# A change to a kernel

A Trainium2 kernel in raw Bass. Each change is traced through the code before it is run; then its result is given, and at the end why.

## The inputs

From the reference program:

~~~python
D_MODEL = 1024
BATCH = 1
SEQ = 256
DEPTH = 2
MIX_WIDTH = D_MODEL
ATTN_HEADS = 8
HEAD_DIM = 64
ATTN_WIDTH = ATTN_HEADS * HEAD_DIM
DILATED_PATTERNS = ((128, 1), (512, 4), (2048, 16))
QUERY_BLOCK = 128
ROPE_THETA = 500000.0
ROPE_DIM = HEAD_DIM // 4
POOL_WINDOWS = (2, 4, 8, 16)
POOL_GROUPS = len(POOL_WINDOWS)
POOL_WIDTH = MIX_WIDTH - ATTN_WIDTH
POOL_GROUP_DIM = POOL_WIDTH // POOL_GROUPS
AB_IN_WIDTH = 3 * ATTN_WIDTH + POOL_WIDTH
SGU_CHUNK = 128
SGU_GROUPS = 8
SGU_WIDTH = MIX_WIDTH
SGU_GROUP_DIM = SGU_WIDTH // SGU_GROUPS
PEER_HEADS = 8
PEER_N_KEYS = 128
PEER_EXPERTS = PEER_N_KEYS * PEER_N_KEYS
PEER_TOPK = 16
PEER_QUERY_DIM = 256
PEER_HALF_DIM = PEER_QUERY_DIM // 2
PEER_TOKEN_BLOCK = 512
N_EVEN = (DEPTH + 1) // 2
N_ODD = DEPTH // 2
RMS_EPS = 1e-6
NEG_INF = -1e30
kernel_name = "hybrid_dilated_pool_sgu_peer_encoder"
_drawn_inputs = setup_inputs
def setup_inputs(seed: int = 0) -> dict:
    key = jax.random.key(seed)
    ks = jax.random.split(key, 20)
    f32 = jnp.float32
    def nrm(k, shape, scale):
        return jax.random.normal(k, shape, f32) * scale
    return {
        "x": nrm(ks[0], (BATCH, SEQ, D_MODEL), 1.0),
        "norm_mix": 1.0 + nrm(ks[1], (DEPTH, D_MODEL), 0.02),
        "norm_ffn": 1.0 + nrm(ks[2], (DEPTH, D_MODEL), 0.02),
        "norm_final": 1.0 + nrm(ks[3], (D_MODEL,), 0.02),
        "ab_w_in": nrm(ks[4], (N_EVEN, D_MODEL, AB_IN_WIDTH), D_MODEL ** -0.5),
        "ab_w_out": nrm(ks[5], (N_EVEN, MIX_WIDTH, D_MODEL), MIX_WIDTH ** -0.5),
        "pool_w": nrm(ks[6], (N_EVEN, POOL_GROUPS, POOL_GROUP_DIM, POOL_GROUP_DIM), POOL_GROUP_DIM ** -0.5),
        "pool_scale": 1.0 + nrm(ks[7], (N_EVEN, POOL_WIDTH), 0.02),
        "c_w_in": nrm(ks[8], (N_ODD, D_MODEL, 2 * SGU_WIDTH), D_MODEL ** -0.5),
        "c_norm": 1.0 + nrm(ks[9], (N_ODD, SGU_WIDTH), 0.02),
        "c_w_s": nrm(ks[10], (N_ODD, SGU_GROUPS, SGU_CHUNK, SGU_CHUNK), SGU_CHUNK ** -0.5),
        "c_b_s": 1.0 + nrm(ks[11], (N_ODD, SGU_GROUPS, SGU_CHUNK), 0.02),
        "c_w_out": nrm(ks[12], (N_ODD, SGU_WIDTH, D_MODEL), SGU_WIDTH ** -0.5),
        "peer_w_q": nrm(ks[13], (DEPTH, D_MODEL, PEER_HEADS * PEER_QUERY_DIM), D_MODEL ** -0.5),
        "peer_sub_keys": nrm(ks[14], (DEPTH, PEER_HEADS, 2, PEER_N_KEYS, PEER_HALF_DIM), PEER_HALF_DIM ** -0.5),
        "peer_w_down": nrm(ks[15], (DEPTH, PEER_EXPERTS, D_MODEL), D_MODEL ** -0.5),
        "peer_w_up": nrm(ks[16], (DEPTH, PEER_EXPERTS, D_MODEL), PEER_HEADS ** -0.5),
    }
def setup_inputs(seed=0):
    import zlib
    import numpy as np
    out = dict(_drawn_inputs(seed))
    spreads = {}
    factors = {}
    for name, (base, spread) in spreads.items():
        noise = np.random.default_rng([zlib.crc32(name.encode()), seed]).standard_normal(out[name].shape)
        drawn = base * np.exp(spread * noise) if base else spread * noise
        out[name] = __import__('jax').numpy.asarray(drawn.astype(out[name].dtype))
    for name, factor in factors.items():
        out[name] = (out[name] * factor).astype(out[name].dtype)
    return out
~~~

## The kernel

This version passes the check below. Parts that the changes do not touch are left out, as marked.

~~~python
from contextlib import ExitStack
import numpy as np
import concourse.bass as bass
from concourse import mybir
F32 = mybir.dt.float32
F32R = mybir.dt.float32r
I32 = mybir.dt.int32
U32 = mybir.dt.uint32
ALU = mybir.AluOpType
ACT = mybir.ActivationFunctionType
AX = mybir.AxisListType
P = 128
LAYERS = 2
SEQ = 256
TILES = SEQ // P
DM = 1024
DC = DM // P
# ... lines 18 to 20 left out
HALF = DM // 2
# ... lines 22 to 27 left out
GROUPS = 8
RH = 8
HALVES = 2 * RH
KEYS = 128
TOPK = 16
# ... lines 33 to 35 left out
BLOCKS = KEYS
# ... lines 37 to 39 left out
TOK = 4
SPARSE = 64
MORE = 32
DENSE_FROM = SPARSE + MORE
DENSE = SEQ - DENSE_FROM
PARTS = P // MORE
PICKS = RH * TOPK // 2
EXPERTS = KEYS * KEYS
# ... lines 48 to 53 left out
ROWS = PICKS + MORE
GATHERS = 2 * ROWS
# ... lines 56 to 63 left out
IDS_AT = 77
TAKE_AT = 26
PIECES, PIECE_AT = 4, (18, 21, 24, 26)
MORE_AT, MORE_TAKE_AT, MORE_GATES_AT = 28, 33, 40
# ... lines 68 to 70 left out
SLOTS = len(DOWN_BANKS)
G_TO = G_FROM + TGROUPS
ONES_FROM, ROWS_AT, ONES = 12, 8, 432
# ... lines 74 to 79 left out
def row_of(n):
    if SPARSE_FIRST <= n < EARLY:
        return True, n - SPARSE_FIRST
    if n >= ROWS - MORE_LAST:
# ... lines 84 to 90 stand in the diff
    filled, last, uses = [0] * RING, [None] * RING, []
    for n in range(LAYERS * GATHERS):
        q = n % GATHERS
# ... lines 94 to 96 left out
        last[slot] = n
    return uses
UP_RAW = 16
UP_CYCLES = (BLOCKS - UP_RAW) // UP_RAW
LAST_FROM, TURNED = BLOCKS - UP_RAW // 2, 4
FIRST_FILLS, RAW_FILLS = UP_CYCLES + 2, UP_CYCLES
# ... lines 103 to 108 stand in the diff
POOLED_FIRST = ((0, 1), (1, 1), (0, 0), (1, 0))
LAST_ORDER = ((BY_TILE, POOLED_FIRST, BY_HALF), (BY_TILE, BY_HALF, BY_HALF))
# ... lines 111 to 116 left out
WS_AT = 2048
# ... lines 118 to 131 left out
GF_AT = 13312
EXTRA_AT, EXTRA_SOON = 4608, 4
assert EXTRA_AT + EXTRA_SOON * DM <= QT_AT and EXTRA_AT + EXTRA * DM <= G_FROM * DENSE
assert all(WIDE + DOWN_RAW + k <= (EXTRA_AT + k * DM) // DENSE for k in range(EXTRA))
RING_AT = BLOCKS * DENSE
SC_AT = (RING_AT, RING_AT - HALVES * KEYS - (24 + RH) * CAND)
# ... lines 138 to 143 stand in the diff
assert HN_AT + DM <= SCALES_AT and SCALES_AT + DENSE + TILES * P <= BLOCKS * SEQ and FIRST_SCALES <= DENSE_FROM
UPT_AT = 14336
# ... lines 146 to 150 left out
assert BS_AT + GROUPS <= SMALL_FREE_AT * DENSE and GF_AT + DM <= GF_FREE_AT * DENSE
ONES_PIECES = -(-(SC_AT[1] - G_FROM * DENSE) // ONES)
assert ONES_FROM + RAW + ONES_PIECES < IDS_AT
# ... lines 154 to 160 stand in the diff
            return ctx.enter_context(nc.sbuf_tensor(name, shape, dt))
        def sem(name):
            return ctx.enter_context(nc.semaphore(name))
        arena = sb("arena", [P, BLOCKS * SEQ], F32)
        xs = sb("xs", [P, TILES, DM], F32)
        ret = sb("ret", [P, DC * SEQ], F32)
# ... lines 167 to 182 left out
        ident = consts[:, 0:P]
        gam = consts[:, P:].rearrange("p (n c) -> p n c", c=DC)
        iota = sb("iota", [P, P], F32)
# ... lines 186 to 189 left out
        primed = sb("primed", [P, 1], F32)
        rinv = sb("rinv", [P, 3, TILES], F32)
        rtmp = sb("rtmp", [P, TILES], F32)
# ... lines 193 to 199 stand in the diff
            v = arena[:, start:start + size]
            if len(dims) == 1:
                return v
            names = "abcd"[:len(dims)]
            return v.rearrange(f"p ({' '.join(names)}) -> p {' '.join(names)}",
                               **{k: d for k, d in zip(names, dims)})
        H = at(0, BLOCKS, DENSE)
# ... lines 207 to 214 left out
        poolm = at(POOLM_AT, TILES, len(WINDOWS), SEQ)
        pooledT = at(POOLED_AT, len(WINDOWS), SEQ)
        ws = at(WS_AT, GROUPS, P)
# ... lines 218 to 225 stand in the diff
        scores = [at(SC_AT[t], HALVES * KEYS) for t in range(TILES)]
        tops = TILES * HALVES * TOPK
# ... lines 228 to 234 left out
        gff = at(GF_AT, DM)
# ... lines 236 to 239 left out
        up_pairs = [low_rows[:, :, :], operand_rows[:, :, :],
                    at(RING_AT + UP_RING * DM, 2, DM), spare[:, :, :],
                    raw[:, 0:2, :], raw[:, 2:4, :], w_raw[:, 0:2, :], w_raw[:, 2:4, :]]
        def up_raw(j):
# ... lines 244 to 249 stand in the diff
        more_index = ret[:, IDX_AT + PICKS:IDX_AT + ROWS].bitcast(U32)
        row_hid, more_hid = ret[:, HID_AT:HID_AT + PICKS], ret[:, HID_AT + PICKS:HID_AT + ROWS]
        both_hid = ret[:, HID_AT:HID_AT + ROWS]
# ... lines 253 to 260 stand in the diff
        def tile_psum(t, k):
            return ps[:, 2 * k + 1 - t, :]
        i1T, i2T, gT = ret[:, 0:SEQ], ret[:, SEQ:2 * SEQ], ret[:, 2 * SEQ:3 * SEQ]
        best = ret[:, BEST_AT:BEST_AT + TILES * P].rearrange("p (t h k) -> p t h k", t=TILES, h=RH)
        cif = ret[:, CIF_AT:CIF_AT + TILES * P].rearrange("p (t n) -> p t n", t=TILES)
        idf = ret[:, IDF_AT:IDF_AT + TILES * P].rearrange("p (t n) -> p t n", t=TILES)
# ... lines 267 to 285 left out
        consts_loaded, tabs_loaded = sem("consts_loaded"), sem("tabs_loaded")
# ... lines 287 to 292 left out
        up_full = [sem(f"up_full{p}") for p in range(UP_PAIRS)]
# ... lines 294 to 309 left out
        q_summed, qT_sb, sc_psum, sc_sb = sem("q_summed"), sem("qT_sb"), sem("sc_psum"), sem("sc_sb")
        best_done, gexp_done, idg_done, idg_psum = (
# ... lines 312 to 318 stand in the diff
        hid_done = sem("hid_done")
        up_summed, upT_zero, upT_done, tiles_psum = sem("up_summed"), sem("upT_zero"), sem("upT_done"), sem("tiles_psum")
        hT_done = sem("hT_done")
        oh1_pool, oh1_equal, oh1_act, oh2_done = sem("oh1_pool"), sem("oh1_equal"), sem("oh1_act"), sem("oh2_done")
        g_mm, gmul_done = sem("g_mm"), sem("gmul_done")
# ... lines 324 to 330 stand in the diff
                for j in range(slots):
                    body(i * slots + j, j)
# ... lines 333 to 356 left out
        def _(sp):
            for l in range(LAYERS):
# ... lines 359 to 362 left out
                if l == 0:
                    for s in range(RAW):
                        if s < 2:
                            ks = slice(s * HALF, (s + 1) * HALF)
                            sp.dma_start(xs[:, :, ks], x_d[:, :, ks]).then_inc(x_loaded[s], 16)
                        sp.dma_start(raw[:, s, :], wm_d[l, s]).then_inc(raw_full[s], 16)
                    sp.dma_start(tab, tab_d).then_inc(tabs_loaded, 16)
                    sp.dma_start(pscale[:, :], pscale_d).then_inc(tabs_loaded, 16)
                    sp.dma_start(iota[:, :], iota_d).then_inc(tabs_loaded, 16)
                def load_mix(b, s):
                    load(wm_d, b, wlo_pool, l * MIX_BLOCKS + b - RAW + 1, s)
# ... lines 374 to 380 stand in the diff
                    sp.dma_start(poolw, poolw_d).then_inc(pool_tabs_loaded, 16)
                else:
                    sp.wait_ge(w_used, l * LAYER)
                    sp.dma_start(ws, ws_d).then_inc(sgu_loaded, 16)
                    sp.dma_start(bs, bs_d).then_inc(sgu_loaded, 16)
                    sp.dma_start(cnorm, cnorm_d).then_inc(sgu_loaded, 16)
                blocks(sp, load_mix, 3 * RAW, 5 * RAW)
                sp.dma_start(gff, gff_d[l]).then_inc(gff_loaded, 16)
                blocks(sp, load_mix, 5 * RAW, 6 * RAW)
                sp.dma_start(subk, subk_d[l]).then_inc(subk_loaded, 16)
                blocks(sp, load_mix, 6 * RAW, 8 * RAW)
                sp.wait_ge(w_used, l * LAYER + Q_FROM)
                def load_extra(b, k):
                    sp.dma_start(extra[k], wd_d[l, b]).then_inc(extra_full[k], 16)
# ... lines 395 to 469 left out
            for t, k in ((0, 0), (1, 0), (1, 1)):
                ks = slice(k * HALF, (k + 1) * HALF)
                if t == 0:
                    sp.wait_ge(scaled_act, k + 1)
                else:
                    sp.wait_ge(hn_done, TILES * LAYERS + k + 1)
                sp.dma_start(out_d[:, t, ks], hn[:, t, ks]).then_inc(out_stored, 16)
            sp.wait_ge(out_stored, 16 * QUARTERS)
        @block.gpsimd
        def _(pool):
            for l in range(LAYERS):
# ... lines 481 to 489 left out
                def gather(q):
                    s, _, last = uses[q + l * GATHERS]
                    if last is not None:
                        pool.wait_ge(row_used, last + 1)
                    if IN_FLIGHT <= q < ROWS:
                        slot, filled, _ = uses[q - IN_FLIGHT + l * GATHERS]
                        pool.wait_ge(row_full[slot], 16 * (filled + 1))
# ... lines 497 to 503 stand in the diff
                    nc.gpsimd.indirect_dma_start(
                        ring[s], None, table, bass.IndirectOffsetOnAxis(ap=index, axis=0)
                    ).then_inc(row_full[s], 16)
                for b in range(MIX_BLOCKS):
                    if b == Q_FROM + 5:
                        pool.wait_ge(gff_loaded, 16 * (l + 1))
                        pool.wait_ge(hn_done, TILES * (l + 1))
                        nc.gpsimd.tensor_tensor(gff, gff, hn[:, 0, :], ALU.mult).then_inc(hng_done, 1)
                    low_part(b, b % RAW, first=l == 0 and b < WLO)
                def build_first(g):
                    if g > 1:
                        pool.wait_ge(g_mm, g - 1 + l * TGROUPS)
                    for k in range(POOL_TOK):
                        t = token_of(g) + k
                        nc.gpsimd.tensor_scalar(oh1g[:, g % 2, k, :], iota[:, :], i1T[:, t:t + 1], gT[:, t:t + 1],
                                                ALU.is_equal, ALU.mult).then_inc(oh1_pool, 1)
# ... lines 520 to 533 left out
            for k in range(2):
                ks = slice(k * HALF, (k + 1) * HALF)
# ... lines 536 to 539 left out
        def _(act):
# ... lines 541 to 546 left out
            def norm_stats(src, junk, ready, base, order=((0, 0), (0, 1), (1, 0), (1, 1))):
                norms[0] += 1
                for i, (t, k) in enumerate(order):
                    ks = slice(k * HALF, (k + 1) * HALF)
# ... lines 551 to 577 left out
            for l in range(LAYERS):
# ... lines 579 to 685 left out
                def take_queries(f):
                    for i in range(4 * f, 4 * f + 4):
# ... lines 688 to 691 left out
                        nc.scalar.activation(qT[:, 2 * i:2 * i + 2, :],
                                             ps[:, i, :].rearrange("p (c t) -> p c t", t=SEQ),
                                             ACT.Copy).then_inc(qT_sb, 1)
# ... lines 695 to 701 left out
                for i in range(8):
                    act.wait_ge(sc_psum, 8 * l + i + 1)
                    nc.scalar.activation(scores[i // 4][:, i % 4 * 512:(i % 4 + 1) * 512], ps[:, i, :], ACT.Copy,
                                         scale=rinv[:, 2, i // 4:i // 4 + 1]).then_inc(sc_sb, 1)
# ... lines 706 to 708 left out
                def activate_hidden(b):
                    act.wait_ge(w_used, b + 1 + l * LAYER + MIX_BLOCKS)
                    part = down_psum(b % SLOTS)
# ... lines 712 to 718 stand in the diff
                    nc.scalar.activation(arena[:, first:first + size],
                                         ident[:, 0:1].to_broadcast([P, size]), ACT.Copy, scale=0.0,
                                         bias=1.0).then_inc(ones_done, 1)
                def take_picks(i):
                    act.wait_ge(pair_found, PIECES * l + i + 1)
                    for half in range(2):
                        here, size = slice(half * SPARSE, (half + 1) * SPARSE), PICKS // PIECES
                        first = half * PICKS + i * size
                        nc.scalar.activation(row_index[here, i * size:(i + 1) * size],
                                             idf[0:SPARSE, 0, first:first + size], ACT.Copy,
                                             bias=float(l * EXPERTS)).then_inc(picks_taken, 1)
                def take_gates():
                    act.wait_ge(idg_done, TILES * l + 1)
                    for half in range(2):
# ... lines 733 to 741 stand in the diff
                        act.wait_ge(more_gates_sb, 16 * PARTS * (l + 1))
                    if g > 1:
                        act.wait_ge(g_mm, g - 1 + l * TGROUPS)
                    for k in range(TOK):
                        t = token_of(g) + k
                        nc.scalar.activation(oh2[:, g % 2, k, :], iota[:, :], ACT.Abs, scale=-1.0,
                                             bias=i2T[:, t:t + 1]).then_inc(oh2_far, 1)
# ... lines 749 to 754 left out
                    nc.scalar.activation(oh2[:, g % 2], oh2[:, g % 2], ACT.Relu, scale=-1.0,
                                         bias=1.0).then_inc(oh2_done, 1)
                def load_between(b):
                    n = b + DOWN_RAW
                    if MORE_GATES_AT <= n < ALONE_FROM and n % 2:
                        j = n % DOWN_RAW
                        nc.scalar.dma_start(down_raw[j], wd_d[l, n]).then_inc(down_arrival(j, l)[0], 16)
                    elif n >= BLOCKS and n % 4 == 3:
                        p = (n - BLOCKS + UP_RAW // 2) // 2
                        nc.scalar.dma_start(up_pair(p), wu_d[l, p]).then_inc(up_full[p], 16)
# ... lines 765 to 768 left out
                for b in range(RAW, BLOCKS):
# ... lines 770 to 774 left out
                    (take_hidden if b - 2 < G_FROM else activate_hidden)(b - 2)
# ... lines 776 to 781 stand in the diff
                        take_gates()
                    if b == MORE_TAKE_AT:
                        take_more_picks()
                    if b == IDS_AT:
                        act.wait_ge(idg_done, TILES * (l + 1))
                        late = BLOCKS * DENSE - SC_AT[1]
                        nc.scalar.activation(arena[:, SC_AT[1]:BLOCKS * DENSE], ident[:, 0:1].to_broadcast([P, late]),
                                             ACT.Copy, scale=0.0, bias=1.0).then_inc(ones_done, 1)
# ... lines 790 to 794 left out
                act.wait_ge(row_used, l * GATHERS + ROWS)
# ... lines 796 to 798 left out
                def load_up_between(q, p):
                    if p % 2:
# ... lines 801 to 807 stand in the diff
                nc.scalar.activation(upT[:, :, 0:DENSE_FROM],
                                     ident[:, 0:1].unsqueeze(1).to_broadcast([P, DC, DENSE_FROM]), ACT.Copy,
                                     scale=0.0).then_inc(upT_zero, 1)
                if l + 1 < LAYERS:
# ... lines 812 to 817 stand in the diff
            act.wait_ge(row_used, LAYERS * GATHERS)
            norm_stats(xs, vn, x_ready, 8 * LAYERS - 4, order=((1, 0), (0, 0), (1, 1), (0, 1)))
            act.wait_ge(rinv_done, norms[0])
            for k in range(2):
                part = hn[:, 0, k * HALF:(k + 1) * HALF]
                act.wait_ge(scaled_pool, k + 1)
                nc.scalar.activation(part, part, ACT.Copy, scale=rinv[:, 0, 0:1]).then_inc(scaled_act, 1)
            act.wait_ge(scaled_act, 2)
            nc.scalar.dma_start(out_d[:, 0, HALF:], hn[:, 0, HALF:]).then_inc(out_stored, 16)
        @block.tensor
        def _(pe):
            def mm(out, lhsT, rhs, start=True, stop=True, shared=False):
                return nc.tensor.matmul(out, lhsT, rhs, start=start, stop=stop, skip_group_check=shared)
# ... lines 831 to 869 left out
            for l in range(LAYERS):
# ... lines 871 to 975 left out
                for b in range(Q_BLOCKS):
# ... lines 977 to 993 left out
                    def add(m, w, part, start=False, stop=False):
# ... lines 995 to 1029 left out
                def down(b):
                    slot, block_in = b % SLOTS, down_slot(b)
                    pe.wait_ge(*down_arrival(b, l))
                    if b < SLOTS:
                        pe.wait_ge(sc_sb, 8 * l + DOWN_BANKS[slot] + 1)
                    elif b - SLOTS < G_FROM:
                        pe.wait_ge(h_done, b - SLOTS + 1 + l * G_FROM)
                    else:
                        pe.wait_ge(hmul_done, b - SLOTS + 1 - G_FROM + l * (BLOCKS - G_FROM))
                    out = down_psum(slot)
                    for c in range(DC):
                        last = mm(out, block_in[:, c * P:(c + 1) * P], hT[:, c, :], c == 0, c == DC - 1)
                    last.then_inc(w_used, 1)
                def token_gates(g):
# ... lines 1044 to 1046 left out
                    if g > 1:
                        pe.wait_ge(gmul_done, g - 1 + l * TGROUPS)
# ... lines 1049 to 1068 stand in the diff
                                        ret[:, BEST_AT + t * P:BEST_AT + (t + 1) * P], ident[:, :])
                for t in range(TILES):
                    last = nc.tensor.transpose(ps[:, 5, SEQ + t * P:SEQ + (t + 1) * P], idf[:, t, :],
# ... lines 1072 to 1080 left out
                pe.wait_ge(hmul_done, (l + 1) * (BLOCKS - G_FROM) - 2)
                def up_bank(b, g, w, first=False, stop=False):
                    for i, c in enumerate(UP_BANKS[g]):
                        last = mm(up_psum(g)[:, i, :], w[:, c * P:(c + 1) * P], block_of(b), first and i == 0, stop,
                                  shared=True)
# ... lines 1086 to 1092 left out
                for b in range(UP_RAW):
                    if b == 2:
                        pe.wait_ge(hmul_done, (l + 1) * (BLOCKS - G_FROM))
# ... lines 1096 to 1104 left out
                def turn_back(g):
                    pe.wait_ge(upT_done, l * len(UP_BANKS) + g + 1)
                    for c in UP_BANKS[g]:
                        k, o = c // (DC // 2), c % (DC // 2) * P
# ... lines 1109 to 1116 stand in the diff
                for b in range(BLOCKS - TURNED, BLOCKS):
                    pe.wait_ge(*last_up_arrival(b, l))
                for g in range(len(UP_BANKS)):
                    for b in range(BLOCKS - TURNED, BLOCKS):
                        last = up_bank(b, g, up_raw(b - LAST_FROM), stop=b == BLOCKS - 1)
                        if g == len(UP_BANKS) - 1 and b < BLOCKS - 1:
                            last.then_inc(w_used, 1)
# ... lines 1124 to 1136 stand in the diff
            steps = [0]
            norms = [0]
            def step(ins):
                steps[0] += 1
                return ins.then_inc(dve_step, 1)
            def settle():
                dve.wait_ge(dve_step, steps[0])
            def norm_scale(kind):
# ... lines 1145 to 1147 left out
                nc.vector.scalar_tensor_tensor(total[:, :], sumsq[:, 0, :], DM * EPS, sumsq[:, 1, :],
                                               ALU.add, ALU.add).then_inc(total_done, 1)
# ... lines 1150 to 1156 left out
                nc.vector.scalar_tensor_tensor(r, rtmp[:, :], 1.5 * DM ** 0.5, r, ALU.add,
                                               ALU.mult).then_inc(rinv_done, 1)
                dve.wait_ge(rinv_done, norms[0])
            def norm_tokens(l):
                norm_scale(2)
                for t in range(TILES):
                    nc.vector.tensor_scalar(scale_rows[:, t, :], ident, 0.0, rinv[:, 2, t:t + 1], ALU.mult,
                                            ALU.add).then_inc(scale_rows_done, 1)
                for k in range(2):
                    ks = slice(k * HALF, (k + 1) * HALF)
# ... lines 1167 to 1172 left out
                dve.wait_ge(hng_done, l + 1)
                for c in range(DC):
                    o = c % 2 * SEQ + DENSE_FROM
                    nc.vector.scalar_tensor_tensor(hT[:, c, :], ps[:, 4 + HALF_BANKS[c // 2], o:o + DENSE],
                                                   gam[:, 2 * l + 1, c:c + 1], scales, ALU.mult,
                                                   ALU.mult).then_inc(hT_done, 1)
            hh_seen = [0]
            def split_chunks(chunks, bank_of, scale):
                for i, c in enumerate(chunks):
# ... lines 1182 to 1185 left out
                    if scale is None:
                        ins = nc.vector.tensor_tensor(hl[:, c, :], src, hh[:, c, :].bitcast(F32), ALU.subtract)
                    else:
                        ins = nc.vector.scalar_tensor_tensor(hl[:, c, :], src, scale(c),
# ... lines 1190 to 1194 left out
            def add_quarter(t, k, bank):
                part = xs[:, t, k * HALF:(k + 1) * HALF]
                nc.vector.tensor_tensor(part, part, ps[:, bank + 2 * t + k, :], ALU.add).then_inc(x_ready, 1)
            nc.vector.memset(primed[:, :], 0.0).then_inc(primed_set, 1)
            dve.wait_ge(consts_loaded, 16)
            for l in range(LAYERS):
                near, far = 4 * l, 4 - 4 * l
# ... lines 1202 to 1208 stand in the diff
                        summed = ps[:, 2 * t:2 * t + 2, :].rearrange("p b (h d) -> p (b h) d", d=HD)
                        s1, s2 = summed[:, :, 0:ROT], summed[:, :, ROT:2 * ROT]
                        cos = tab[:, 0, t, :].unsqueeze(1).to_broadcast([P, 2 * HEADS, ROT])
# ... lines 1212 to 1224 left out
                        nc.vector.tensor_tensor(qk[:, :, ROT:2 * ROT], rot[:, 1], s1, ALU.add).then_inc(rot_done, 1)
# ... lines 1226 to 1230 left out
                    def weigh(h):
# ... lines 1232 to 1235 left out
                        nc.vector.reduce_max(rowmax[:, h, :], probs[:, h, :].rearrange(
                            "p (t k) -> p t k", k=SEQ), AX.X, negate=True).then_inc(nmax_done, 1)
# ... lines 1238 to 1268 left out
                else:
# ... lines 1270 to 1274 left out
                    for i in range(QUARTERS):
                        t, k = divmod(i, 2)
                        dve.wait_ge(sgu_psum, i + 1)
                        bias = bs[:, 4 * k:4 * k + 4].unsqueeze(2).to_broadcast([P, 4, P])
# ... lines 1279 to 1281 left out
                    for i, (t, k) in enumerate(LAST_ORDER[l][1]):
                        ks = slice(k * HALF, (k + 1) * HALF)
                        dve.wait_ge(proj_sb, 12 + i + 1)
                        nc.vector.tensor_tensor(u_sb[:, t, ks], u_sb[:, t, ks], ps[:, near + 2 * t + k, :],
                                                ALU.mult).then_inc(gated_done, 1)
# ... lines 1287 to 1296 left out
                def top16(rows, t):
                    for r in range(0, len(rows), 8):
                        some = rows[r:r + 8]
                        for half in (slice(0, 8), slice(8, 16)):
# ... lines 1301 to 1304 left out
                            for vals, top, pos in some:
                                step(nc.vector.max_index(pos[:, half], top[:, half], vals))
                            if half.start == 0:
                                settle()
# ... lines 1309 to 1326 stand in the diff
                def dots(first, last):
                    for q in range(first, last):
                        wait_row(q)
                        row = ring[uses[q + l * GATHERS][0]]
                        more, j = row_of(q)
                        nc.vector.scalar_tensor_tensor(
                            row, row, 1.0, more_rows if more else h_rows, ALU.mult, ALU.mult,
                            accum_out=(more_hid if more else row_hid)[:, j:j + 1]).then_inc(row_used, 1)
                early = [0]
# ... lines 1336 to 1342 stand in the diff
                for t in range(TILES):
                    dve.wait_ge(sc_sb, 8 * l + 4 * (t + 1))
# ... lines 1345 to 1349 left out
                    if t == 0:
                        dve.wait_ge(sc_sb, 8 * (l + 1))
                        dve.wait_ge(hng_done, l + 1)
# ... lines 1353 to 1417 left out
                def gate(g, hiddens):
# ... lines 1419 to 1421 left out
                    part, gates = H[:, :, g * TOK:(g + 1) * TOK], ps[:, 5 + g % 2, :].rearrange("p (t i) -> p i t", t=TOK)
                    nc.vector.tensor_tensor(part, part, gates, ALU.mult).then_inc(gmul_done, 1)
                def hidden(b, gates=TGROUPS):
                    dve.wait_ge(h_psum, b - G_FROM + 1 + hiddens_before)
                    dve.wait_ge(gmul_done, gates + gates_before)
                    part = block_of(b)
                    nc.vector.tensor_tensor(part, part, down_psum(b % SLOTS), ALU.mult).then_inc(hmul_done, 1)
                def axpy(n):
                    q = ROWS + n
                    wait_row(q)
                    more, j = up_row_of(n)
# ... lines 1433 to 1436 left out
                    else:
                        dve.wait_ge(row_used, q + l * GATHERS)
                        ins = nc.vector.scalar_tensor_tensor(out, row, coef[:, j:j + 1], out, ALU.mult, ALU.add)
                    ins.then_inc(row_used, 1)
# ... lines 1441 to 1462 left out
                dve.wait_ge(g_mm, (l + 1) * TGROUPS)
# ... lines 1464 to 1473 stand in the diff
            norm_scale(0)
            dve.wait_ge(gfin_loaded, 16)
            for k in range(2):
                ks = slice(k * HALF, (k + 1) * HALF)
                nc.vector.scalar_tensor_tensor(hn[:, 1, ks], xs[:, 1, ks], rinv[:, 0, 1:2], cnorm[:, ks],
                                               ALU.mult, ALU.mult).then_inc(hn_done, 1)
def shape_tables():
# ... lines 1481 to 1490 left out
    for g, win in enumerate(WINDOWS):
        for t in range(SEQ):
            lo, hi = max(t - win // 2, 0), min(t + win - win // 2, SEQ)
            poolm[lo:hi, g, t] = 1.0 / (hi - lo)
# ... lines 1495 to 1506 stand in the diff
    from concourse import mybir as _mybir
# ... lines 1508 to 1513 left out
    half = DM // 2
# ... lines 1515 to 1517 left out
    arrays = {
# ... lines 1519 to 1535 left out
        "gff": _np.broadcast_to(a["norm_ffn"][:, None, :], (LAYERS, P, DM)),
        "rows": a["peer_w_down"].reshape(LAYERS * EXPERTS, DM),
# ... lines 1538 to 1544 stand in the diff
        arr = _np.ascontiguousarray(arrays[name])
        feeds[f"in_{name}"] = arr
# ... lines 1547 to 1552 left out
~~~

## The check

Each version is built for the chip and then run in the instruction-level simulator with its race detector on. The run must end, and the outputs must be finite and agree with the reference within bounds. A version can fail by a data race, a semaphore race, a deadlock, NaN or inf, wrong values, a read of memory that it has not written, or a refusal by the build. The simulator fills memory that was never written with NaN and refuses most reads of bytes that still belong to an earlier tile.

## Change 1, to the kernel above

~~~diff
--- before.py
+++ after.py
@@ -84,7 +84,7 @@
         return True, n - PICKS
     return False, n if n < EARLY else n - MORE + MORE_LAST
 def up_row_of(n):
-    return (True, n - PICKS) if n >= PICKS else (False, n)
+    return (True, n) if n < MORE else (False, n - MORE)
 def token_of(g):
     return DENSE_FROM + g * TOK
 def ring_uses():
@@ -103,6 +103,9 @@
 UP_BANKS = ((0, 1, 2), (3, 4), (5, 6), (7,))
 PAIRS, UP_PAIRS, LAST_PAIR = BLOCKS // 2, UP_RAW // 2, LAST_FROM // 2
 UP_EARLY = 2
+PARTS_AT, LAST_PART_AT = 5, 6
+PARTS_ADDED, LAST_PART_ADDED = 66, 80
+assert PARTS == 4 and MORE * 2 == SPARSE
 RING_PAIR, SPARE_PAIR, RAW_PAIRS = 2, 3, UP_PAIRS // 2
 BY_TILE = ((0, 0), (0, 1), (1, 0), (1, 1))
 BY_HALF = ((0, 0), (1, 0), (0, 1), (1, 1))
@@ -138,6 +141,7 @@
 EQ_AT = SC_AT[1] + HALVES * KEYS
 CD_AT = EQ_AT + 24 * CAND
 HT_AT = RING_AT + RING * DM
+assert HT_AT + 2 * DM <= BLOCKS * SEQ
 SCALES_AT, FIRST_SCALES = HT_AT + DC * DENSE, 96
 SCALE_PIECES = ((0, 0, DENSE_FROM, P), (P - DENSE_FROM, 1, 0, FIRST_SCALES - P + DENSE_FROM),
                 (SEQ, 1, FIRST_SCALES - P + DENSE_FROM, P))
@@ -154,7 +158,7 @@
 IDX_AT, HID_AT, GATE_AT = 768, 864, 960
 BEST_AT, CIF_AT, IDF_AT, CI_AT = 1024, 1280, 1536, 1792
 def build_trunk(nc, x_d, consts_d, gfin_d, tab_d, iota_d, lncount_d, poolm_d, poolw_d,
-                pscale_d, wm_d, ws_d, bs_d, cnorm_d, subk_d, wd_d, wu_d, gff_d, sel_d, rows_d, up_rows_d, out_d):
+                pscale_d, wm_d, ws_d, bs_d, cnorm_d, subk_d, wd_d, wu_d, gff_d, rows_d, up_rows_d, out_d):
     ctx = ExitStack()
     with ctx:
         def sb(name, shape, dt):
@@ -193,7 +197,6 @@
         stats = sb("stats", [P, 3, HEADS, TILES], F32)
         rowmax, rowsum, rowinv = stats[:, 0], stats[:, 1], stats[:, 2]
         gsum = sb("gsum", [P, 2 * TILES, RH], F32)
-        sel = sb("sel", [P, 4 * P + PARTS], F32)
         ps = ctx.enter_context(nc.psum_tensor("ps", [P, 8, 512], F32))
         def at(start, *dims):
             size = int(np.prod(dims))
@@ -218,8 +221,6 @@
         cnorm = at(CN_AT, DM)
         bs = at(BS_AT, GROUPS)
         tab = at(BS_AT, 2, TILES, ROT)
-        more_to, sparse_to, sparse_of, more_of = (sel[:, i * P:(i + 1) * P] for i in range(4))
-        part_of = sel[:, 4 * P:]
         hn = at(HN_AT, TILES, DM)
         qT = at(QT_AT, HALVES, SEQ)
         subk = at(SUBK_AT, HALVES, KEYS)
@@ -244,6 +245,7 @@
             return up_pairs[j // 2][:, j % 2, :]
         def up_pair(p):
             return up_pairs[p].rearrange("p b n -> p (b n)")
+        moved = [at(HT_AT + i * DM, DM) for i in range(2)]
         sums, more_sums = oh_buf[:, 0:DM], ret[:, BEST_AT:BEST_AT + DM]
         upT = at(UPT_AT, DC, SEQ)
         row_index = ret[:, IDX_AT:IDX_AT + PICKS].bitcast(U32)
@@ -253,8 +255,6 @@
         row_gate = ret[:, GATE_AT:GATE_AT + PICKS]
         more_gate = stats[:, 0:2].rearrange("p a h t -> p (a h t)")[:, 0:MORE]
         row_coef, more_coef = ret[:, 0:PICKS], ret[:, PICKS:ROWS]
-        more_found = ret[:, 0:MORE]
-        spread = ret[:, 2 * SEQ:2 * SEQ + P].rearrange("p (b j) -> p b j", j=MORE)
         h_rows = ps[:, 2:4, :].rearrange("p b n -> p (b n)")
         def up_psum(g):
             return ps[:, 4 + g, 0:len(UP_BANKS[g]) * DENSE].rearrange("p (c t) -> p c t", t=DENSE)
@@ -312,7 +312,7 @@
             sem("best_done"), sem("gexp_done"), sem("idg_done"), sem("idg_psum"))
         whi_done, wlo_pool, w_used = sem("whi_done"), sem("wlo_pool"), sem("w_used")
         h_done, h_psum, hmul_done = sem("h_done"), sem("h_psum"), sem("hmul_done")
-        gff_loaded, hng_done, h_rows_psum = sem("gff_loaded"), sem("hng_done"), sem("h_rows_psum")
+        gff_loaded, hng_done, h_rows_done = sem("gff_loaded"), sem("hng_done"), sem("h_rows_done")
         ones_done, picks_taken, gates_taken = sem("ones_done"), sem("picks_taken"), sem("gates_taken")
         row_full = [sem(f"row_full{s}") for s in range(RING)]
         row_used = sem("row_used")
@@ -324,7 +324,8 @@
         ids_split, oh2_far = sem("ids_split"), sem("oh2_far")
         pair_found = sem("pair_found")
         more_rows_sb, more_gates_sb = sem("more_rows_sb"), sem("more_gates_sb")
-        more_ids_psum, more_found_done, more_taken = sem("more_ids_psum"), sem("more_found_done"), sem("more_taken")
+        more_taken = sem("more_taken")
+        parts_moved, parts_added, sums_moved = sem("parts_moved"), sem("parts_added"), sem("sums_moved")
         dve_step = sem("dve_step")
         def blocks(eng, body, first, last, slots=RAW):
             with eng.Fori(first // slots, last // slots) as i:
@@ -374,7 +375,6 @@
                 blocks(sp, load_mix, RAW, 2 * RAW)
                 if l == 0:
                     sp.dma_start(lncount, lncount_d).then_inc(tabs_loaded, 16)
-                    sp.dma_start(sel[:, :], sel_d).then_inc(tabs_loaded, 16)
                 blocks(sp, load_mix, 2 * RAW, 3 * RAW)
                 if l == 0:
                     sp.dma_start(poolm, poolm_d).then_inc(pool_tabs_loaded, 16)
@@ -497,7 +497,7 @@
                     table = rows_d if q < ROWS else up_rows_d
                     more, j = row_of(q) if q < ROWS else up_row_of(q - ROWS)
                     if q < ROWS and more and j == 0:
-                        pool.wait_ge(more_taken, l + 1)
+                        pool.wait_ge(more_taken, PARTS * (l + 1))
                     if q < ROWS and not more and j % (PICKS // PIECES) == 0:
                         pool.wait_ge(picks_taken, 2 * (PIECES * l + j // (PICKS // PIECES) + 1))
                     index = (more_index if more else row_index)[:, j:j + 1]
@@ -712,7 +712,7 @@
                     nc.scalar.activation(part, part, ACT.Gelu_apprx_tanh).then_inc(h_psum, 1)
                 def write_ones(i):
                     if i == 0:
-                        act.wait_ge(h_rows_psum, l + 1)
+                        act.wait_ge(h_rows_done, 2 * (l + 1))
                         act.wait_ge(more_rows_sb, 16 * PARTS * (l + 1))
                     first = G_FROM * DENSE + i * ONES
                     size = min(first + ONES, SC_AT[1]) - first
@@ -733,9 +733,16 @@
                         here, picks = slice(half * SPARSE, (half + 1) * SPARSE), slice(half * PICKS, (half + 1) * PICKS)
                         nc.scalar.activation(row_gate[here], bb[0:SPARSE, picks], ACT.Copy).then_inc(gates_taken, 1)
                 def take_more_picks():
-                    act.wait_ge(more_found_done, l + 1)
-                    nc.scalar.activation(more_index, more_found, ACT.Copy,
-                                         bias=float(l * EXPERTS)).then_inc(more_taken, 1)
+                    act.wait_ge(idg_done, TILES * l + 1)
+                    for i in range(PARTS):
+                        nc.scalar.activation(more_index[i * MORE:(i + 1) * MORE],
+                                             idf[SPARSE:DENSE_FROM, 0, i * MORE:(i + 1) * MORE], ACT.Copy,
+                                             bias=float(l * EXPERTS)).then_inc(more_taken, 1)
+                def take_rows():
+                    act.wait_ge(hng_done, l + 1)
+                    for half in range(2):
+                        nc.scalar.activation(h_rows[half * SPARSE:(half + 1) * SPARSE], gff[0:SPARSE],
+                                             ACT.Copy).then_inc(h_rows_done, 1)
                 def finish_one_hots(g):
                     if g == 0:
                         act.wait_ge(ids_split, l + 1)
@@ -776,6 +783,8 @@
                     load_between(b - 2)
                     if ONES_FROM + RAW <= b < ONES_FROM + RAW + ONES_PIECES:
                         write_ones(b - ONES_FROM - RAW)
+                    if b == ROWS_AT:
+                        take_rows()
                     if b in PIECE_AT:
                         take_picks(PIECE_AT.index(b))
                     if b == TAKE_AT:
@@ -801,7 +810,17 @@
                         act.wait_ge(w_used, l * LAYER + UP_FROM + 2 * q - UP_RAW + 2)
                         nc.scalar.dma_start(up_pair(p), wu_d[l, bass.ds(q, 1)].rearrange("b p n -> p (b n)")
                                             ).then_inc(up_full[p], 16)
-                blocks(act, load_up_between, UP_PAIRS, UP_PAIRS * UP_CYCLES, UP_PAIRS)
+                def move_part(i, to):
+                    nc.scalar.activation(to[SPARSE:DENSE_FROM], more_sums[i * MORE:(i + 1) * MORE],
+                                         ACT.Copy).then_inc(parts_moved, 1)
+                blocks(act, load_up_between, UP_PAIRS, UP_PAIRS * PARTS_AT, UP_PAIRS)
+                act.wait_ge(row_used, l * GATHERS + ROWS + MORE)
+                move_part(0, moved[0])
+                move_part(1, moved[1])
+                blocks(act, load_up_between, UP_PAIRS * PARTS_AT, UP_PAIRS * LAST_PART_AT, UP_PAIRS)
+                act.wait_ge(parts_added, 2 * (l + 1))
+                move_part(3, moved[0])
+                blocks(act, load_up_between, UP_PAIRS * LAST_PART_AT, UP_PAIRS * UP_CYCLES, UP_PAIRS)
                 for p in range(RAW_PAIRS):
                     load_up_between(UP_PAIRS * UP_CYCLES + p, p)
                 act.wait_ge(w_used, l * LAYER + UP_FROM + UPT_FREE_AT)
@@ -812,6 +831,12 @@
                     for s in range(RAW):
                         high_part((l + 1) * LAYER + s, s, less=up_loads_short(l + 1), after_up=True)
                 for g, chunks in enumerate(UP_BANKS):
+                    if g == 2:
+                        act.wait_ge(row_used, (l + 1) * GATHERS)
+                        for k in range(2):
+                            ks = slice(k * HALF, (k + 1) * HALF)
+                            nc.scalar.activation(moved[0][0:SPARSE, ks], sums[SPARSE:P, ks],
+                                                 ACT.Copy).then_inc(sums_moved, 1)
                     act.wait_ge(up_summed, l * len(UP_BANKS) + g + 1)
                     nc.scalar.activation(upT[:, chunks[0]:chunks[-1] + 1, DENSE_FROM:], up_psum(g),
                                          ACT.Copy).then_inc(upT_done, 1)
@@ -1049,20 +1074,9 @@
                     for k in range(TOK):
                         last = mm(ps[:, 5 + g % 2, k * P:(k + 1) * P], oh2[:, g % 2, k, :], oh1g[:, g % 2, k, :])
                     last.then_inc(g_mm, 1)
-                for b in range(ROWS_AT):
-                    down(b)
-                pe.wait_ge(hng_done, l + 1)
-                pe.wait_ge(sc_sb, 8 * l + 4)
-                for k in range(2):
-                    last = mm(ps[:, 2 + k, :], sparse_of, gff[:, k * HALF:(k + 1) * HALF])
-                last.then_inc(h_rows_psum, 1)
-                for b in range(ROWS_AT, MORE_AT):
+                for b in range(IDS_AT):
                     down(b)
                 pe.wait_ge(sc_sb, 8 * (l + 1))
-                pe.wait_ge(idg_done, TILES * l + 1)
-                mm(ps[:, 5, 0:P], more_of, idf[:, 0, :]).then_inc(more_ids_psum, 1)
-                for b in range(MORE_AT, IDS_AT):
-                    down(b)
                 pe.wait_ge(idg_done, TILES * (l + 1))
                 for t in range(TILES):
                     nc.tensor.transpose(ps[:, 5, t * P:(t + 1) * P],
@@ -1109,8 +1123,7 @@
                         last = nc.tensor.transpose(tile_psum(1, k)[:, o:o + P], upT[:, c, P:SEQ], ident[:, :])
                         if c == DC - 1:
                             last.then_inc(w_used, 1)
-                        last = mm(tile_psum(0, k)[:, o:o + P], upT[:, c, 0:P], ident[:, :], o == 0, c == DC - 1,
-                                  shared=True)
+                        last = nc.tensor.transpose(tile_psum(0, k)[:, o:o + P], upT[:, c, 0:P], ident[:, :])
                         if o + P == HALF:
                             last.then_inc(tiles_psum, 1)
                 pe.wait_ge(upT_zero, l + 1)
@@ -1124,13 +1137,6 @@
                     last.then_inc(up_summed, 1)
                     if g:
                         turn_back(g - 1)
-                pe.wait_ge(row_used, (l + 1) * GATHERS)
-                for k in range(2):
-                    for of, part in ((sparse_to, sums), (more_to, more_sums)):
-                        last = mm(tile_psum(0, k), of, part[:, k * HALF:(k + 1) * HALF], False,
-                                  of is more_to and k == 0, shared=True)
-                    if k == 0:
-                        last.then_inc(tiles_psum, 1)
                 turn_back(len(UP_BANKS) - 1)
         @block.vector
         def _(dve):
@@ -1202,7 +1208,7 @@
                 split_chunks(range(DC), paired(far), lambda c: gam[:, 2 * l, c:c + 1])
                 norm_scale(0)
                 if l == 0:
-                    dve.wait_ge(tabs_loaded, 80)
+                    dve.wait_ge(tabs_loaded, 64)
                     for t in range(TILES):
                         dve.wait_ge(proj_sb, 2 * (t + 1))
                         qk = proj[:, t, 0:2 * 512].rearrange("p (h d) -> p h d", d=HD)
@@ -1309,18 +1315,6 @@
                                 for vals, top, pos in some:
                                     step(nc.vector.match_replace(vals, top[:, half], vals, LOWEST))
                             early_dot(t)
-                        if t and not found_rows[0]:
-                            find_more_rows()
-                            found_rows[0] = True
-                found_rows = [False]
-                def find_more_rows():
-                    dve.wait_ge(more_ids_psum, l + 1)
-                    step(nc.vector.tensor_tensor(spread, ps[:, 5, 0:P].rearrange("p (b j) -> p b j", j=MORE),
-                                                 part_of.unsqueeze(2).to_broadcast([P, PARTS, MORE]), ALU.mult))
-                    settle()
-                    nc.vector.reduce_sum(more_found, spread.rearrange("p b j -> p j b"),
-                                         AX.X).then_inc(more_found_done, 1)
-                    dve.wait_ge(more_found_done, l + 1)
                 def wait_row(q):
                     slot, filled, _ = uses[q + l * GATHERS]
                     dve.wait_ge(row_full[slot], 16 * (filled + 1))
@@ -1336,7 +1330,7 @@
                 def early_dot(t):
                     if t:
                         if not early[0]:
-                            dve.wait_ge(h_rows_psum, l + 1)
+                            dve.wait_ge(h_rows_done, 2 * (l + 1))
                             dve.wait_ge(more_rows_sb, 16 * PARTS * (l + 1))
                         dots(early_after(early[0] - 1), early_after(early[0]))
                         early[0] += 1
@@ -1464,10 +1458,42 @@
                 step(nc.vector.tensor_tensor(row_coef, row_hid, row_gate, ALU.mult))
                 step(nc.vector.tensor_tensor(more_coef, more_hid, more_gate, ALU.mult))
                 settle()
+                def add_to(tokens, part, k):
+                    ks = slice(k * HALF, (k + 1) * HALF)
+                    out = xs[tokens, 0, ks]
+                    settle()
+                    return nc.vector.tensor_tensor(out, out, part[tokens, ks], ALU.add)
+                sparse_tokens, more_tokens = slice(0, SPARSE), slice(SPARSE, DENSE_FROM)
                 for n in range(ROWS):
                     axpy(n)
+                    if n == PARTS_ADDED:
+                        dve.wait_ge(row_used, l * GATHERS + ROWS + MORE)
+                        dve.wait_ge(parts_moved, 3 * l + 2)
+                        for k in range(2):
+                            step(add_to(more_tokens, more_sums, k))
+                        for k in range(2):
+                            step(add_to(more_tokens, moved[0], k))
+                        for k in range(2):
+                            add_to(more_tokens, moved[1], k).then_inc(parts_added, 1)
+                    if n == LAST_PART_ADDED:
+                        dve.wait_ge(parts_moved, 3 * (l + 1))
+                        dve.wait_ge(parts_added, 2 * (l + 1))
+                        for k in range(2):
+                            step(add_to(more_tokens, moved[0], k))
+                def add_sparse(k):
+                    step(add_to(sparse_tokens, sums, k))
+                    dve.wait_ge(sums_moved, 2 * l + k + 1)
+                    step(add_to(sparse_tokens, moved[0], k))
+                dve.wait_ge(row_used, (l + 1) * GATHERS)
+                add_sparse(0)
+                if l + 1 == LAYERS:
+                    add_sparse(1)
+                settle()
                 for i, (t, k) in enumerate(((1, 0), (0, 0), (1, 1), (0, 1))):
-                    dve.wait_ge(tiles_psum, 3 * l + min(i + 1, 3))
+                    if i == 2 and l + 1 < LAYERS:
+                        add_sparse(1)
+                        settle()
+                    dve.wait_ge(tiles_psum, 2 * l + i // 2 + 1)
                     part = xs[:, t, k * HALF:(k + 1) * HALF]
                     nc.vector.tensor_tensor(part, part, tile_psum(t, k), ALU.add).then_inc(x_ready, 1)
             dve.wait_ge(x_ready, 8 * LAYERS)
@@ -1495,12 +1521,8 @@
             poolm[t, g, t] -= 1.0
     poolm = poolm.reshape(TILES, P, len(WINDOWS), SEQ).transpose(1, 0, 2, 3)
     ones = np.ones((P, 1), f)
-    p, t = np.arange(P)[:, None], np.arange(P)[None, :]
-    own, more = t == p % SPARSE, t == SPARSE + p % MORE
-    part = t[:, :PARTS] == p // MORE
-    sel = np.concatenate([more, own, own.T, more.T, part], axis=1).astype(f)
     return {"tab": tab, "lncount": lncount, "poolm": poolm, "ident": np.eye(P, dtype=f),
-            "iota": ones * np.arange(P, dtype=f), "sel": sel}
+            "iota": ones * np.arange(P, dtype=f)}
 def kernel(**inputs):
     import numpy as _np
     import concourse.bacc as _bacc
@@ -1538,7 +1560,7 @@
         "up_rows": a["peer_w_up"].reshape(LAYERS * EXPERTS, DM),
     }
     order = ["x", "consts", "gfin", "tab", "iota", "lncount", "poolm", "poolw", "pscale",
-             "wm", "ws", "bs", "cnorm", "subk", "wd", "wu", "gff", "sel", "rows", "up_rows"]
+             "wm", "ws", "bs", "cnorm", "subk", "wd", "wu", "gff", "rows", "up_rows"]
     nc = _bacc.Bacc("TRN2", target_bir_lowering=False, num_devices=1)
     feeds, args = {}, []
     for name in order:
~~~

### Trace

1. Hunks in order.
- `up_row_of`: the first 32 up rows become "more" rows, then 64 picks.
- New constants `PARTS_AT` 5, `LAST_PART_AT` 6, `PARTS_ADDED` 66, `LAST_PART_ADDED` 80, with asserts.
- `sel`, its views, its DMA, argument and table go. `tabs_loaded` waits for 64 instead of 80.
- `moved`: two DM-wide arena views at `HT_AT`.
- `more_found` and `spread` go. `h_rows_psum` becomes `h_rows_done`.
- `more_taken` counts to `PARTS`. New semaphores `parts_moved`, `parts_added`, `sums_moved`.
- ACT: `take_more_picks` in four copies, `take_rows` into PSUM banks 2 and 3, `move_part`, sums copies at g == 2.
- PE: selector matmuls removed; tile 0 is transposed plainly; `tiles_psum` is 2 per layer.
- DVE: `find_more_rows` removed; `add_to` and `add_sparse` added.

2. Up row order. ROWS = 64 + 32 = 96. n = 0 gives (True, 0), n = 31 (True, 31), n = 32 (False, 0), n = 95 (False, 63). Gather and axpy both call `up_row_of`, so table row and coefficient stay paired. For `q >= ROWS` the gather needs no new index wait, since `more_index` was already read by the down gathers. `more_sums` is `ret[1024:2048]`, which holds `best` and `idf`; it is now first written at n = 0. Does a reader remain? The DVE has waited `g_mm, (l + 1) * TGROUPS`, which follows the PE transposes of those bytes, and ACT's index copies precede the gathers whose dots fed the coefficients. That closes it for the printed readers.

3. `moved` space. The scale assert gives HT_AT + 1280 + 160 + 256 <= 32768, so RING is at most 10. With RING = 10, HT_AT = 20480 + 10240 = 30720, and 30720 + 2048 = 32768: exactly fits the new assert. Could `hT` still be read when `move_part` writes? The DVE waits for `g_mm` and performs the hidden multiplies, and ACT's `activate_hidden` waits for `w_used` of the down blocks, before the up phase. The last read of hT is therefore behind ACT.

4. `take_more_picks`. Part i copies `idf[64:96, 0, 32i:32i+32]` to `more_index[32i:32i+32]`, so row p gets token 64 + p % 32 and pick block p // 32, matching what `sel` chose before. Start partitions are 0, 32, 64, 96. The wait `idg_done, TILES * l + 1` covers tile 0. Four increments, Pool waits `PARTS * (l + 1)`: 4, then 8. Could ACT sit at b = 33 waiting on a DVE that waits for a more row? The needed `idg_done` belongs to t = 0, and `early_dot` does work only for t = 1, so there is no cycle.

5. `take_rows`. It waits `hng_done`, then copies `gff[0:64]` to `h_rows[0:64]` and `h_rows[64:128]`, fp32 into PSUM, a legal 4-byte write by the Trainium skill's PSUM page. Do banks 2 and 3 still belong to the scores? ACT itself evacuated those banks, each after `sc_psum`, before block 8. The later PE user is `turn_back`, which needs `upT_done`, sent by ACT after `row_used, l * GATHERS + ROWS`, so all dots have read. Down blocks used neither bank while the old PE wrote h_rows at the same b = 8. Readers wait `h_rows_done, 2 * (l + 1)`, and `write_ones` holds the same wait before overwriting gff.

6. Parts, ACT side. UP_PAIRS = 8, UP_CYCLES = (128 - 16) / 16 = 7. The loops are Fori(1,5), Fori(5,6), Fori(6,7): the whole old range, no pair twice. ACT waits `row_used, l * 192 + 128`, reached by axpy n = 31. Part 0 goes to `moved[0][64:96]`, part 1 to `moved[1][64:96]`; `parts_moved` reaches 3l + 2. Part 3 waits `parts_added, 2 * (l + 1)`, then raises it to 3l + 3.

7. Parts, DVE side. After n = 66 the DVE waits 3l + 2 and adds part 2 in place, since `more_sums[64:96]` already sits on the token partitions, then moved[0], then moved[1]. Each `add_to` calls `settle()` before issue, so at n = 66 each read of xs follows the earlier write. `parts_added` rises only on the moved[1] adds, behind a settle that covers the moved[0] reads; overwriting moved[0] with part 3 is ordered. At n = 80 the wait 3(l + 1) and `parts_added` precede the last add. All four parts are added once.

8. Can ACT's new waits stall the ring? For the parts ACT needs only n = 31 and n = 66 from the DVE. The gathers need `row_used`, and PE up work needs loads already issued. The DVE at 66 needs ACT past trip 4, whose `w_used` waits name earlier PE blocks. At g == 2 ACT wants all 192 rows; PE `turn_back(1)` needs `upT_done` only to 2, already sent. No loop appears.

9. Sparse sums. `moved[0][0:64]` takes `sums[64:128]`; token p % 64 means partitions p and p + 64 share a token, so the two adds complete it. `sums_moved` goes 2l + 1, 2l + 2, matching `2 * l + k + 1`. Part 3 was on partitions 64 to 95, so no byte overlaps.

10. PSUM tiles. `turn_back` signals at c = 3 and c = 7 after the tile 0 transpose; the tile 1 transpose of that c is earlier, and MATMULs complete in program order. Tiles (t, 0) are banks 1 and 0, (t, 1) banks 3 and 2. Waits are 2l + 1 for i = 0, 1 and 2l + 2 for i = 2, 3. The chunk c = 4 goes to banks 2 and 3, so the DVE reading 0 and 1 does not collide. Tile 0 columns 0 to 95 of upT are zeroed under `upT_zero`, so the later add leaves the sparse sums intact.

11. In layer 0, `add_sparse(1)` runs after two `x_ready` signals. Could a layer 1 writer touch `moved[0]` or `sums` then? The junk view of ACT's `norm_stats` call in layer 1 is among left-out lines. On the last layer both halves are added before any signal, ahead of the hn writes. The printed lines show no conflicting writer.

12. `tabs_loaded`: tab, pscale, iota, lncount give 4 * 16 = 64. `sel` leaves the signature, `order` and the dictionary together.

13. Forecast: no fault met. The riskiest new access is ACT overwriting moved[0] with part 3, closed by `act.wait_ge(parts_added, 2 * (l + 1))`; the residual doubt is the late half in layer 0. A pass is expected.

Verdict before the run: it passes the check (chance of passing: 77 in 100).

### Result

The version passed the check. It also gave the right result on a Trainium2 chip.

## Why change 1 passed

A near version failed with a data race:

~~~text
RaceCondition: Single-core race (core 0)
READ(ret) without proper synchronization with prior op WRITE(ret) which is Activation instruction #189, but this READ is only synchronized with Activation instructions through #188.
Prior Instruction I-3668 : ACT Activation out=[dt.uint32@ret_set+66368:[[2048, 32], [1, 32]]] in=[dt.float32@ret_set+132640:[[2048, 32], [1, 32]], 0, 1, 0] func=ActivationFunctionType.Copy  update:S[more_taken]++1
[cut]
~~~

From that version to this one (the hunks that bear on the fault; 3 others are left out):

~~~diff
--- before.py
+++ after.py
@@ -498,5 +498,5 @@
                     more, j = row_of(q) if q < ROWS else up_row_of(q - ROWS)
                     if q < ROWS and more and j == 0:
-                        pool.wait_ge(more_taken, l + 1)
+                        pool.wait_ge(more_taken, PARTS * (l + 1))
                     if q < ROWS and not more and j % (PICKS // PIECES) == 0:
                         pool.wait_ge(picks_taken, 2 * (PIECES * l + j // (PICKS // PIECES) + 1))
~~~

The easiest place to break was the hand-over of the "more" indices. One index copy became four: `take_more_picks` loops over `range(PARTS)` and each copy ends `.then_inc(more_taken, 1)`. Every down or up gather of a "more" row reads a column of `more_index` on all 128 partitions, so its first use must follow all four. The passing line is `pool.wait_ge(more_taken, PARTS * (l + 1))`: 4 in layer 0, 8 in layer 1.

The near version kept `pool.wait_ge(more_taken, l + 1)`, met in layer 0 after one copy. The message names a write with `update:S[more_taken]++1` that is not covered: the read is synchronized only through Activation #188, the write is #189. With rows of 2048 elements, the output offset 66368 is 32 * 2048 + 832, and 832 is `IDX_AT + PICKS`; the input offset 132640 is 64 * 2048 + 1568, which is `IDF_AT` plus 32. So #189 is the copy for i = 1. The reader is likely the Pool gather; the printed part of the message does not name it.

The deciding rule comes from the code and the message: where several compute instructions of one engine each add one to the same semaphore, a wait on it covers only as many of them as its count. Another new hand-over, `parts_added`, is held by `act.wait_ge(parts_added, 2 * (l + 1))` against two increments per layer.

The trace in hindsight. The forecast was right. Step 4 decided it: "Four increments, Pool waits `PARTS * (l + 1)`: 4, then 8" is exactly the count that the near version lacked. Step 13 ranked the `moved[0]` overwrite as riskier; that is closed too, by step 7.

Recounted: 128 for `ROWS + MORE`, ring bound 10, 64 for `tabs_loaded`, 192 gathers per layer.

Step 3 needs only its bound on the left-out `RING`, not the value; step 5 rests on the unseen `DOWN_BANKS`, and step 11 on `norm_stats`' unseen junk view. The passing run settles both for the simulator, and the right result on the chip agrees.

To carry over. When one producer instruction is split into several that each increment the same semaphore, check that every wait on it counts all of them, per layer, before the first read of the whole buffer.
